# A change to a kernel

A Trainium2 kernel in raw Bass. Each change is traced through the code before it is run; then its result is given, and at the end why.

## The inputs

From the reference program:

~~~python
D_MODEL = 1024
BATCH = 1
SEQ = 512
DEPTH = 2
HEAD_DIM = 64
N_HEADS = 16
D_MIX = N_HEADS * HEAD_DIM
N_HEADS_A = 8
N_KV_A = 2
WINDOW = 128
N_HEADS_B = 4
MOBA_BLOCK = 256
MOBA_TOPK = 3
N_HEADS_C = 4
C_KV_LATENT = 128
N_IDX_HEADS = 4
IDX_DIM = 64
DSA_TOPK = 256
D_FF = 2816
N_BUCKETS = 32
MAX_DISTANCE = 128
RMS_EPS = 1e-6
Q_BLOCK = 128
A_Q = N_HEADS_A * HEAD_DIM
A_KV = N_KV_A * HEAD_DIM
B_QKV = N_HEADS_B * HEAD_DIM
C_Q = N_HEADS_C * HEAD_DIM
C_QIDX = N_IDX_HEADS * IDX_DIM
COL_SIZES = (A_Q, A_KV, A_KV, B_QKV, B_QKV, B_QKV, C_Q, C_KV_LATENT, C_QIDX, IDX_DIM, N_IDX_HEADS)
D_IN = A_Q + 2 * A_KV + 3 * B_QKV + C_Q + C_KV_LATENT + C_QIDX + IDX_DIM + N_IDX_HEADS
N_A_LAYERS = DEPTH // 2
N_B_LAYERS = DEPTH - N_A_LAYERS
A_HEADS = 8
A_HEAD_DIM = D_MODEL // A_HEADS // 2
B_HEADS = 16
B_HEAD_DIM = D_MODEL // B_HEADS
CONV_WIDTH = 3
SUBLN_EPS = 1e-5
NEG_INF = -1e30
_drawn_inputs = setup_inputs
def setup_inputs(seed=0):
    out = dict(first_inputs(seed))
    for name, value in second_inputs(seed + 1).items():
        if name != "x":
            out[name + "_2"] = value
    return out
def setup_inputs(seed=0):
    import zlib
    import numpy as np
    out = dict(_drawn_inputs(seed))
    spreads = {}
    factors = {'a_lam_q1_2': 3.794, 'a_lam_k1_2': 3.22, 'b_f_2': 25.896, 'b_norm_pre_2': 6.304}
    for name, (base, spread) in spreads.items():
        noise = np.random.default_rng([zlib.crc32(name.encode()), seed]).standard_normal(out[name].shape)
        drawn = base * np.exp(spread * noise) if base else spread * noise
        out[name] = __import__('jax').numpy.asarray(drawn.astype(out[name].dtype))
    for name, factor in factors.items():
        out[name] = (out[name] * factor).astype(out[name].dtype)
    return out
~~~

## The kernel

This version passes the check below. Parts that the changes do not touch are left out, as marked.

~~~python
import math
from contextlib import ExitStack
import numpy as np
import concourse.bass as bass
from concourse import mybir
T, D, F, P = 512, 1024, 2816, 128
DEPTH, HD = 2, 64
KT, NT = D // P, T // P
FB = F // P
HALVES = 2
FH = FB // HALVES
BUCKETS, MAX_DIST, WINDOW = 32, 128, 128
D_IN, D_KVF = 2244, 2064
HA, HB, HC, HI = 8, 4, 4, 4
TOPK = T // 4
SCALE = HD ** -0.5
# ... lines 17 to 19 left out
NEAR = 2 * P
# ... lines 21 to 23 left out
QA, KA, VA, QB, KB, VB, QC, CKV, QI, KI = 0, 4, 5, 6, 8, 10, 12, 14, 15, 17
W_IN_ORDER = [KI, QI, QI + 1, CKV] + list(range(CKV))
KI_COLS = D_IN - KI * P
# ... lines 27 to 31 left out
def kind(name):
    return "ffn" if name[:3] == "ffn" else name.split("_")[0]
# ... lines 34 to 37 left out
SLOT_AT = {0: 0, 1: T, 3: 2 * T - P, 2: 2 * T}
# ... lines 39 to 48 left out
def program(nc, A, out, stages):
    f32, f32r = mybir.dt.float32, mybir.dt.float32r
    ALU, ACT, AX = mybir.AluOpType, mybir.ActivationFunctionType, mybir.AxisListType
    DS = bass.ds
    UNIT, BASE = [], {}
    UNITS = {
# ... lines 55 to 66 left out
    XT_USES = KT // 2
    pre_norms = [n for n in stages if n != "final"]
    PRE = {}
    for n in pre_norms:
        PRE[n] = len(PRE)
        if n == "fox":
            PRE["fox_q"] = len(PRE)
    STAT, ROOT, POOL_SUM, SQ_FIRST, X_FIRST, NEXT = {}, {}, {}, {}, {}, {}
    squares = 0
    for a, b in zip(stages, stages[1:]):
        NEXT[a] = b
    CHAINED = ("diff", "conv_0", "fox", "conv_1")
    SQUARED = ("ffn1_0",) + CHAINED
    for n in stages:
        STAT[n], ROOT[n] = len(STAT), len(ROOT)
# ... lines 82 to 88 left out
        if n in MIX:
            STAT["ckv_" + n], ROOT["ckv_" + n] = len(STAT), len(ROOT)
            SQ_FIRST["ckv_" + n] = squares
            squares += 1
        if n in CHAINED:
# ... lines 94 to 100 stand in the diff
    JOB, HEAD, OUTB, VT_FIRST = {}, {}, {}, {}
    jobs = heads = turned = 0
    for n in stages:
# ... lines 104 to 107 left out
    FF = {n: FB * i for i, n in enumerate(n for n in stages if n[:3] in ("ffn", "con"))}
    CV = {n: FB * i for i, n in enumerate(n for n in stages if n[:4] == "conv")}
    ctx = ExitStack()
    with ctx:
# ... lines 112 to 117 left out
        def put(name, shape, at=None, dt=f32):
            size = 4 * int(np.prod(shape[1:]))
            return nc.alloc_sbuf_tensor_at(name, shape, dt, offset=room(size) if at is None else at)
        def sem(name):
            return ctx.enter_context(nc.semaphore(name))
        xres = put("xres", [P, KT, T])
        h_hi, h_lo = (put(n, [P, KT, T], dt=f32r) for n in ("h_hi", "h_lo"))
        raw = [put(f"w_raw{i}", [P, FH, P]) for i in range(2)]
        w_hi = [put(f"w_hi{i}", [P, FH, P], dt=f32r) for i in range(2)]
        w_lo = [put(f"w_lo{i}", [P, FH, P], dt=f32r) for i in range(2)]
# ... lines 128 to 134 left out
        big_at = room(4 * 24 * T)
        act_hi = put("act_hi", [P, FH, T], big_at, f32r)
        act_lo = put("act_lo", [P, FH, T], big_at + 4 * FH * T, f32r)
        proj = put("proj", [P, 24, T], big_at)
        pen_bias = [put(f"pen_bias{i}", [P, PACK], big_at + 4 * (18 * T + i * PACK)) for i in range(2)]
        val_at = room(4 * 8 * T)
        v_win = put("v_win", [P, NT, P], val_at)
        v_blk = put("v_blk", [P, NT, 2 * P], val_at + 4 * T)
        v_sp = put("v_sp", [P, NT, HD], val_at + 4 * 3 * T)
        k_swap = put("k_swap", [P, T], val_at + 4 * 4 * T)
        k_idx = put("k_idx", [P, T], val_at + 4 * 6 * T)
# ... lines 146 to 152 stand in the diff
        third = put("probs2", [P, PACK], score_at)
        in_proj = put("probs2_mix", [P, PACK], big_at + 4 * CKV * T)
        PROBS = {"mix": pair + [in_proj], "fox": pair + [third],
# ... lines 156 to 162 left out
        tap_v = put("tap_v", [P, T], prob_at + 8 * T)
        prod = put("prod", [P, T], prob_at + 12 * T)
        scaled_g, scaled_v = put("scaled_g", [P, T], prob_at + 16 * T), put("scaled_v", [P, T], score_at)
        norm_t = [put(f"norm_t{i}", [P, T], prob_at + 4 * i * T) for i in range(4)]
# ... lines 167 to 173 stand in the diff
        probs_t = put("probs_t", [P, PACK], turned_at)
        rstd2 = put("rstd2", [P, T], turned_at)
        v_sp_t = put("v_sp_t", [P, T], big_at + 4 * 23 * T)
        ssq, rms, rstd = put("ssq", [P, T]), put("rms", [P, T]), put("rstd", [P, T])
        ident, ones = put("ident", [P, P]), put("ones", [P, P])
        gain_rows, gains = put("gain_rows", [P, P], turned_at), put("gains", [P, P])
        conv_rows = [put(f"conv_rows{i}", [4 * FB, P], turned_at + 4 * P * (1 + i)) for i in range(4)]
        conv = put("conv", [P, DEPTH, 4, 2 * FB])
# ... lines 182 to 192 left out
        spare = put("spare", [P, 1])
        eps_c, sub_eps, mean_p = put("eps_c", [P, 1]), put("sub_eps", [P, 1]), put("mean_p", [P, P])
# ... lines 195 to 199 left out
        brow_d = [nc.dram_tensor(f"bias_rows{i}", [8, P, SPAN], f32, kind="Internal") for i in range(3)]
        bank = [ctx.enter_context(nc.psum_tensor(f"bank{i}", [P, T], f32)) for i in range(8)]
        FIRST = {BASE[n] + i: bank[3 + (BASE[n] + i) % 2] for n in stages if n != "final" for i in range(2)}
# ... lines 203 to 208 stand in the diff
        raw_full = [sem("raw_full0"), sem("raw_full1")]
        hi_ready, lo_ready = sem("hi_ready"), sem("lo_ready")
        mm_done = sem("mm_done")
        bank_free = [sem("bank_free0"), sem("bank_free1")]
        consts, x_in, x_turned = sem("consts"), sem("x_in"), sem("x_turned")
        gains_in, rows_in, gains_turned, rows_turned, rows_out = (
            sem("gains_in"), sem("rows_in"), sem("gains_turned"), sem("rows_turned"), sem("rows_out"))
        small_in = sem("small_in")
        tab_mm, tab_row, tab_dram, tab_back = sem("tab_mm"), sem("tab_row"), sem("tab_dram"), sem("tab_back")
        ssq_ready, pool_step = sem("ssq_ready"), sem("pool_step")
        sq_ready, h_used = sem("sq_ready"), sem("h_used")
# ... lines 220 to 225 stand in the diff
        idxw_turned, dots_ready, rel_ready, score_ready = (sem("idxw_turned"), sem("dots_ready"), sem("rel_ready"),
                                                           sem("score_ready"))
        score_masked, pen_ready, penb_ready = sem("score_masked"), sem("pen_ready"), sem("penb_ready")
        ckvn_ready, kvup_done, kv_ready = sem("ckvn_ready"), sem("kvup_done"), sem("kv_ready")
        vt_turned, vt_ready = sem("vt_turned"), sem("vt_ready")
        s_ready, s_biased, p_ready, sink_ready = sem("s_ready"), sem("s_biased"), sem("p_ready"), sem("sink_ready")
        sinkin_ready = sem("sinkin_ready")
        pn_ready, pt_turned = sem("pn_ready"), sem("pt_turned")
        pt_act, pt_dve, pv_done = sem("pt_act"), sem("pt_dve"), sem("pv_done")
        ohi_ready, o_ready, o_sq = sem("ohi_ready"), sem("o_ready"), sem("o_sq")
# ... lines 236 to 240 left out
        y_turned, y_out, stored = sem("y_turned"), sem("y_out"), sem("stored")
        dve_step = sem("dve_step")
        def wait_evacuated(eng, c, j=0):
            eng.wait_ge(bank_free[c % 2], XT_USES + c // 2 + 1 + j)
# ... lines 245 to 285 left out
        gain_at, at = {}, 0
# ... lines 287 to 290 left out
        def gain(name, l, k):
            return gains[:, gain_at[name, l] + k:gain_at[name, l] + k + 1]
        PRE_GAIN = {"ffn1_0": ("ffn1_norm", 0), "mix_0": ("mix_norm", 0), "ffn2_0": ("ffn2_norm", 0),
                    "ffn1_1": ("ffn1_norm", 1), "mix_1": ("mix_norm", 1), "ffn2_1": ("ffn2_norm", 1),
                    "final": ("final_norm", 0), "diff": ("a_norm_pre_2", 0), "conv_0": ("ffn_norm_pre_2", 0),
                    "fox": ("kv_norm_2", 0), "fox_q": ("b_norm_pre_2", 0), "conv_1": ("ffn_norm_pre_2", 1)}
# ... lines 297 to 301 left out
        out_units = {n: BASE[n] + len(UNITS[kind(n)]) - KT for n in stages}
        BEFORE = {b: a for a, b in NEXT.items()} | {stages[0]: None}
        FOLLOW = {a: b for a, b in NEXT.items() if b not in CHAINED and b != "final"}
        LAST_USE = {n: (BASE["fox"] + 2 * KT if n == "fox_q" else out_units[BEFORE[n]] + KT - 1) for n in USED if n != "fox_q" or "fox" in BASE}
        SQUARES = {n: (proj if n == "ffn1_0" else acc) for n in SQUARED}
        CONV_FF = {n: sum(FB for m in stages[:i] if kind(m) == "conv") for i, n in enumerate(stages)}
        def wait_x(eng, stage, k):
            if stage is None:
                eng.wait_ge(bank_free[k % 2], k // 2 + 1)
            elif stage in X_FIRST:
                eng.wait_ge(x_done, X_FIRST[stage] + k + 1)
            else:
                wait_evacuated(eng, out_units[stage] + k)
        block = ctx.enter_context(nc.Block())
        @block.sync
        def _(sp):
# ... lines 318 to 369 left out
            for name in stages:
# ... lines 371 to 389 left out
                    columns(c + 1 + 3 * KT, kview(A["b_w_o_2"], 0), KT)
                elif kind(name) == "conv":
                    w = kview(A["ffn_w_in_2"], l)
# ... lines 393 to 399 stand in the diff
            steps = [0]
            def chain(ins):
                steps[0] += 1
                ins.then_inc(pool_step, 1)
# ... lines 404 to 413 left out
            def sum_squares(wait_block, src, n=KT):
                for k in range(n):
                    wait_block(k)
                    if k == 0:
                        chain(nc.gpsimd.tensor_tensor(ssq[:, :], src[:, k, :], src[:, k, :], ALU.mult))
                        continue
                    chain(nc.gpsimd.tensor_tensor(psq[:, :], src[:, k, :], src[:, k, :], ALU.mult))
                    add = nc.gpsimd.tensor_tensor(ssq[:, :], ssq[:, :], psq[:, :], ALU.add)
                    if k < n - 1:
                        chain(add)
                    else:
                        add.then_inc(ssq_ready, 1)
# ... lines 426 to 454 left out
            for name in stages:
# ... lines 456 to 478 left out
                if name == "fox":
# ... lines 480 to 487 left out
                    for h in range(16):
                        row, col = 32 * (h % 4), h // 4
                        for n, part in enumerate(fparts):
                            to, r = (decay_q, row + n) if n < 2 else (decay_k, row + n)
                            pool.dma_start(to[r:r + 1, col, :],
                                           part[FG_ROW + h:FG_ROW + h + 1, :]).then_inc(decay_in, 16)
# ... lines 494 to 503 stand in the diff
            def hi(c, j=0, also=None):
                if c >= len(UNIT):
                    return
                nk, cols = UNIT[c]
                if also is not None:
                    act.wait_ge(*also)
                if c >= 2:
                    act.wait_ge(mm_done, c - 1 + 2 * j)
                act.wait_ge(raw_full[c % 2], 16 * (c // 2 + 1) + 16 * j)
                nc.scalar.activation(w_hi[c % 2][:, 0:nk, 0:cols], raw[c % 2][:, 0:nk, 0:cols],
                                     ACT.Copy).then_inc(hi_ready, 1)
            def root(name, n):
                nc.scalar.activation(spare[:, :], eps_c[:, :], ACT.Sqrt)
                if ROOT[name]:
                    act.wait_ge(rstd_ready, ROOT[name])
                act.wait_ge(sum_ready, STAT[name] + 1)
                nc.scalar.activation(rms[:, :], STATB[:, :], ACT.Sqrt, bias=eps_c[:, 0:1],
                                     scale=1.0 / n).then_inc(rms_ready, 1)
            def h_high(name, k):
                g, l = PRE_GAIN[name]
                if name != "fox_q":
                    wait_x(act, BEFORE[name], k)
                if name in USED:
                    if k < KT - 1:
                        act.wait_ge(h_used, USED[name] + k + 1)
# ... lines 529 to 534 stand in the diff
                    nc.scalar.activation(SQUARES[name][:, k, :], xres[:, k, :], ACT.Square).then_inc(sq_ready, 1)
# ... lines 536 to 545 stand in the diff
                    for k in range(KT - 1):
                        h_high(follow, k)
                hi(c + KT + 1)
                if follow:
                    h_high(follow, KT - 1)
# ... lines 551 to 570 left out
            def conv_ff(name):
# ... lines 572 to 575 left out
                for hf in range(HALVES):
# ... lines 577 to 599 left out
                    pair(0, first=True)
                    with act.Fori(1, FH - 1) as j:
                        pair(j)
# ... lines 603 to 609 stand in the diff
                    w = dst.shape[2]
                    nc.scalar.activation(dst, TURN[g % 2][:, 0:NT * w].rearrange("p (b w) -> p b w", w=w),
                                         ACT.Copy).then_inc(vt_ready, 1)
# ... lines 613 to 692 left out
            def channel_rows():
                act.wait_ge(rows_turned, 1 + 2 * DEPTH)
                nc.scalar.activation(g_few[:, :], bank[7][:, 4 * T // 5:4 * T // 5 + DEPTH + 1], ACT.Copy).then_inc(rows_out, 1)
                for i in range(2 * DEPTH):
                    nc.scalar.activation(conv[:, i // 2, 2 * (i % 2):2 * (i % 2) + 2, :],
                                         bank[7][:, 4 * FB * i:4 * FB * (i + 1)].rearrange("p (c j) -> p c j", c=2),
                                         ACT.Copy).then_inc(rows_out, 1)
                for r, (_, _, heads) in enumerate(TABLES):
                    for a, w in ((0, T), (1, P)):
                        act.wait_ge(tab_mm, 2 * r + a + 1)
                        nc.scalar.activation(brow[r][0:heads, T * a:T * a + w], bank[5 + a][0:heads, 0:w],
                                             ACT.Copy).then_inc(tab_row, 1)
                act.wait_ge(lam_ready, 1)
# ... lines 706 to 712 stand in the diff
                    continue
                hi(c + 2)
                if name in SQUARED:
                    hi(c + 3)
# ... lines 717 to 723 left out
                elif kind(name) == "mix":
                    l = MIX[name]
                    for i, cb in enumerate(W_IN_ORDER):
# ... lines 727 to 748 left out
                        if i == 14:
# ... lines 750 to 752 left out
                            nc.scalar.activation(v_sp_t[HD:P, :], OUT[HD:P, :], ACT.Copy).then_inc(kv_ready, 1)
                    turn_values(name, [v_win[:, :, :], v_blk[:, :, 0:P], v_blk[:, :, P:2 * P], v_sp[:, :, :]])
                    attention(name)
                    down_parts(c + 18, name)
                elif kind(name) == "diff":
                    for i in range(2, 3 * KT):
# ... lines 759 to 765 stand in the diff
                        if i >= 2:
                            hi(c + i + 2)
                        if i == 4:
                            wait_evacuated(act, c)
                            nc.scalar.activation(z, z, ACT.Identity, bias=bf_col[FG_ROW:FG_ROW + 16, :],
                                                 scale=1.0).then_inc(fg_act, 1)
# ... lines 772 to 774 left out
                            nc.scalar.activation(e, e, ACT.Exp, scale=-1.0).then_inc(fg_act, 1)
                        if i == 6:
                            act.wait_ge(fg_one, 1)
                            nc.scalar.activation(cq, u, ACT.Ln).then_inc(fg_act, 1)
                        if i == 2 * KT - 1:
                            for k in range(KT):
# ... lines 781 to 797 stand in the diff
            steps = [0]
            def mark(ins):
                steps[0] += 1
                ins.then_inc(dve_step, 1)
                return steps[0]
            def chain(ins):
                dve.wait_ge(dve_step, mark(ins))
            def lo(c, j=0):
                if c >= len(UNIT):
                    return
                nk, cols = UNIT[c]
                dve.wait_ge(hi_ready, c + 1 + 2 * j)
                nc.vector.tensor_tensor(w_lo[c % 2][:, 0:nk, 0:cols], raw[c % 2][:, 0:nk, 0:cols],
                                        w_hi[c % 2][:, 0:nk, 0:cols].bitcast(f32), ALU.subtract).then_inc(lo_ready, 1)
            def invert(name):
                dve.wait_ge(rms_ready, ROOT[name] + 1)
                dst = rstd if name in BASE else rstd2
                nc.vector.reciprocal(dst[:, :], rms[:, :]).then_inc(rstd_ready, 1)
                dve.wait_ge(rstd_ready, ROOT[name] + 1)
            def h_low(name, k):
                g, l = PRE_GAIN[name]
# ... lines 819 to 836 stand in the diff
            def act_low(count, jj):
# ... lines 838 to 844 stand in the diff
                    dve.wait_ge(mm_done, c + 1 + 2 * j)
                    if how == "half":
                        ins = nc.vector.scalar_tensor_tensor(xres[:, DS(n, 1), :], got, 0.5, xres[:, DS(n, 1), :],
                                                             ALU.mult, ALU.add)
                    elif how == "add":
                        ins = nc.vector.tensor_tensor(xres[:, DS(n, 1), :], got, xres[:, DS(n, 1), :], ALU.add)
                    elif how == "set":
                        ins = nc.vector.tensor_scalar(acc[:, DS(n, 1), :], got, 1.0, None, ALU.mult)
                    else:
                        ins = nc.vector.tensor_tensor(acc[:, DS(n, 1), :], got, acc[:, DS(n, 1), :], ALU.add)
                    ins.then_inc(bank_free[b], 1)
                with dve.Fori(0, KT // 2 - 1) as j:
# ... lines 857 to 862 stand in the diff
                if follow:
                    for k in range(KT - 1):
                        h_low(follow, k)
                take(c + KT - 1, KT - 1)
                if follow:
                    h_low(follow, KT - 1)
                lo(c + KT + 1)
# ... lines 870 to 893 left out
            def conv_ff(name):
                l = int(name[-1])
                for hf in range(HALVES):
# ... lines 897 to 905 left out
                    def pair(j, first=False):
# ... lines 907 to 920 left out
                        if not first:
                            dve.wait_ge(act_ready, a0 + j)
                        dve.wait_ge(gelu_ready, cv + 1 + j)
                        nc.vector.tensor_tensor(prod[:, :], gated[:, :], tap_v[:, :], ALU.mult).then_inc(prod_ready, 1)
                    pair(0, first=True)
                    with dve.Fori(1, FH - 1) as j:
# ... lines 927 to 933 stand in the diff
                dve.wait_ge(rel_ready, 3 * l + t)
                chain(nc.vector.tensor_scalar(dst, rel[:, 0, 0:w], w_idx[:, t, 0:1], None, ALU.mult))
                for h in range(1, HI):
                    ins = nc.vector.scalar_tensor_tensor(dst, rel[:, h, 0:w], w_idx[:, t, h:h + 1], dst, ALU.mult, ALU.add)
                    if h < HI - 1:
                        chain(ins)
                ins.then_inc(score_ready, 1)
# ... lines 941 to 968 left out
                    nc.vector.tensor_tensor_reduce(biased[:, off(i):off(i) + w], SCORES[i][:, 0:w], job["bias"](i), -SCALE,
                                                   floor, ALU.add, ALU.min, nmax[:, g % 4, i:i + 1]).then_inc(s_biased, 1)
# ... lines 971 to 1085 left out
            for name in stages:
# ... lines 1087 to 1106 left out
                elif kind(name) == "mix":
                    l = MIX[name]
                    for i, cb in enumerate(W_IN_ORDER):
# ... lines 1110 to 1120 left out
                        if i == 9:
                            invert("ckv_" + name)
                            nc.vector.scalar_tensor_tensor(ckv_n[:, :], proj[:, CKV, :], g_ckv[:, l:l + 1], rstd2[:, :],
                                                           ALU.mult, ALU.mult).then_inc(ckvn_ready, 1)
# ... lines 1125 to 1128 left out
                elif kind(name) == "diff":
                    make_lambda()
                    for i in range(3 * KT):
                        divided(c + i, proj[:, i, :])
# ... lines 1133 to 1139 stand in the diff
                        if i == 0:
                            gates = slice(FG_ROW, FG_ROW + 16)
                            divided(c, z, 0, gates)
# ... lines 1143 to 1162 left out
                        if i == 11:
# ... lines 1164 to 1166 left out
                            chain(nc.vector.tensor_scalar(minus_high, high.bitcast(f32), -1.0, None, ALU.mult))
                            nc.vector.tensor_scalar(minus_low, low.bitcast(f32), -1.0, None, ALU.mult).then_inc(fg_ready, 1)
                        if i == 2 * KT - 1:
# ... lines 1170 to 1180 stand in the diff
                b = c % 2
                nk, cols = UNIT[c]
                pe.wait_ge(lo_ready, c + 1 + 2 * j)
                if c - 2 not in FIRST:
                    pe.wait_ge(bank_free[b], XT_USES + c // 2 + j)
                for k in range(nk):
                    pe.wait_ge(ready, count + k + 1)
                    for n, (w, x) in enumerate(((w_hi, x_hi), (w_hi, x_lo), (w_lo, x_hi))):
                        mm = nc.tensor.matmul(result(c)[0:cols, :], w[b][:, k, 0:cols], x[:, k, :],
# ... lines 1190 to 1193 left out
            def gemm_both(c, count):
                for s in range(2):
                    pe.wait_ge(lo_ready, c + s + 1)
                    pe.wait_ge(bank_free[(c + s) % 2], XT_USES + (c + s) // 2)
                for k in range(KT):
                    pe.wait_ge(h_ready, count + k + 1)
                    for s in range(2):
                        b = (c + s) % 2
                        cols = UNIT[c + s][1]
                        for n, (w, x) in enumerate(((w_hi, h_hi), (w_hi, h_lo), (w_lo, h_hi))):
                            mm = nc.tensor.matmul(result(c + s)[0:cols, :], w[b][:, k, 0:cols], x[:, k, :],
# ... lines 1205 to 1213 stand in the diff
                    stat_of_sums(name)
                    gemm(c + 1, h_hi, h_lo, h_ready, count)
            def gemm_pairs(c, n, x_hi, x_lo, ready, count, first=0):
                with pe.Fori(first, n // 2) as j:
                    for s in range(2):
                        gemm(c + 2 * first + s, x_hi, x_lo, ready, count, j - first if first else j)
            def stat_free(name):
                if name in ROOT and ROOT[name]:
                    pe.wait_ge(rms_ready, ROOT[name])
# ... lines 1223 to 1234 stand in the diff
                    pe.wait_ge(sq_ready, SQ_FIRST[name] + k + 1)
                    mm = nc.tensor.matmul(STATB[:, :], ones[:, :], b, start=(k == 0), stop=(k == len(blocks) - 1))
                mm.then_inc(sum_ready, 1)
            def turn_values(stage, groups):
                for g, (src, width, rows) in enumerate(groups):
                    if g >= 2:
                        pe.wait_ge(vt_ready, VT_FIRST[stage] + g - 1)
                    for b in range(NT):
                        mm = nc.tensor.transpose(TURN[g % 2][:, width * b:width * (b + 1)], src[:, P * b:P * (b + 1)],
# ... lines 1244 to 1354 left out
            for name in stages:
# ... lines 1356 to 1360 left out
                if kind(name) in ("ffn", "conv"):
                    for hf in range(HALVES):
                        if hf == 0:
                            first_units(name, c, h0)
                            if name == stages[0]:
                                channel_rows()
# ... lines 1367 to 1373 stand in the diff
                    for i in range(2, 8):
                        gemm(c + i, h_hi, h_lo, h_ready, h0)
                        if i == 3:
                            wait_evacuated(pe, c)
                            pe.wait_ge(shifted, 2 * l + 1)
                            for t in range(1, NT):
                                mm = nc.tensor.transpose(OUT[:, HI * (t - 1):HI * t], proj[HD:KI_COLS, KI, P * t:P * (t + 1)],
# ... lines 1381 to 1411 left out
                elif kind(name) == "diff":
                    first_units(name, c, h0)
                    gemm(c + 2, h_hi, h_lo, h_ready, h0)
                    gemm(c + 3, h_hi, h_lo, h_ready, h0)
                    gemm_pairs(c, 3 * KT, h_hi, h_lo, h_ready, h0, first=2)
                    wait_evacuated(pe, c + 3 * KT - 2)
# ... lines 1418 to 1424 stand in the diff
                    gemm(c + 3, h_hi, h_lo, h_ready, h0)
                    gemm_pairs(c + 4, 2 * KT - 4, h_hi, h_lo, h_ready, h0)
                    gemm(c + 2 * KT, h_hi, h_lo, h_ready, h0, release=True)
                    gemm_pairs(c + 1 + 2 * KT, KT, h_hi, h_lo, h_ready, KT * PRE["fox_q"])
                    wait_evacuated(pe, c + 3 * KT - 1)
                    wait_evacuated(pe, c + 3 * KT)
# ... lines 1431 to 1445 stand in the diff
_INS = ["x", "rel_bias_table", "ffn1_norm", "ffn1_w_gate", "ffn1_w_up", "ffn1_w_down", "mix_norm", "w_in", "attn_sinks",
        "kv_norm_c", "w_kv_up_c", "w_out", "ffn2_norm", "ffn2_w_gate", "ffn2_w_up", "ffn2_w_down", "final_norm",
# ... lines 1448 to 1465 left out
~~~

## The check

Each version is built for the chip and then run in the instruction-level simulator with its race detector on. The run must end, and the outputs must be finite and agree with the reference within bounds. A version can fail by a data race, a semaphore race, a deadlock, NaN or inf, wrong values, a read of memory that it has not written, or a refusal by the build. The simulator fills memory that was never written with NaN and refuses most reads of bytes that still belong to an earlier tile.

## Change 1, to the kernel above

~~~diff
--- before.py
+++ after.py
@@ -94,7 +94,7 @@
             STAT["post_" + n], ROOT["post_" + n] = len(STAT), len(ROOT)
             POOL_SUM["post_" + n] = len(POOL_SUM)
             SQ_FIRST["post_" + n] = squares
-            squares += 1
+            squares += 2
             X_FIRST[n] = KT * len(X_FIRST)
     T_FIRST = {n: KT * i for i, n in enumerate(n for n in stages if n in CHAINED)}
     USED = {n: (KT - 1) * i for i, n in enumerate(n for n in [m for m in stages if m[:4] == "ffn2"] + ["fox_q"])}
@@ -146,7 +146,7 @@
         k_sp = put("k_sp", [P, T], val_at + 4 * 7 * T)
         v_all = put("v_all", [P, NT, D], val_at)
         acc = put("acc", [P, KT, T], val_at)
-        xtok = put("xtok", [P, NT, D], val_at)
+        xtok, ytok = put("xtok", [P, NT, D], val_at), put("ytok", [P, NT, D], big_at)
         prob_at = room(2 * 4 * PACK)
         score_at = room(4 * PACK)
         pair = [put("probs0", [P, PACK], prob_at), put("probs1", [P, PACK], prob_at + 4 * PACK)]
@@ -167,7 +167,8 @@
         biased_at = room(4 * PACK)
         biased = put("biased", [P, PACK], biased_at)
         sq = [put(f"sq{i}", [P, T], biased_at + 4 * i * T) for i in range(2)]
-        psq = put("psq", [P, T], biased_at + 0)
+        sq_last = [sq[1], put("sq_last", [P, T], prob_at + 16 * T)]
+        psq = put("psq", [P, T], biased_at)
         fgate = [put(f"fgate{i}", [P, T], prob_at + 4 * i * T) for i in range(5)]
         fparts = [put(f"fparts{i}", [P, T], prob_at + 4 * at * T, f32r) for i, at in enumerate((0, 1, 2, 4))]
         turned_at = room(4 * PACK)
@@ -203,6 +204,9 @@
         def result(c):
             return FIRST.get(c, bank[c % 2])
         STATB, OUT = bank[2], bank[7]
+        HALF = [slice(0, T // 2), slice(T // 2, T)]
+        STAT_HALF = [STATB[:, HALF[0]], OUT[:, HALF[1]]]
+        EARLY_HALF = [bank[3], bank[4]]
         SCORES = [bank[0], bank[1], bank[3], bank[4]]
         DOTS = [bank[3], bank[4], bank[5], bank[6]]
         TURN = [bank[5], bank[6], bank[2]]
@@ -220,6 +224,9 @@
         sum_ready, rms_ready, rstd_ready = sem("sum_ready"), sem("rms_ready"), sem("rstd_ready")
         t_ready, hhi_ready, h_ready = sem("t_ready"), sem("hhi_ready"), sem("h_ready")
         x_done = sem("x_done")
+        half_done, half_taken = sem("half_done"), sem("half_taken")
+        sq_first, sum_first, rms_first, rstd_first = sem("sq_first"), sem("sum_first"), sem("rms_first"), sem("rstd_first")
+        t_first, x_first, hhi_first, h_first = sem("t_first"), sem("x_first"), sem("hhi_first"), sem("h_first")
         silu_ready, gate_ready, prod_ready, acthi_ready, act_ready = sem("silu_ready"), sem("gate_ready"), sem("prod_ready"), sem("acthi_ready"), sem("act_ready")
         gelu_ready, tap_ready, conv_step, conv_done = sem("gelu_ready"), sem("tap_ready"), sem("conv_step"), sem("conv_done")
         shifted = sem("shifted")
@@ -393,7 +400,7 @@
                     ff(name, w[:, :, 0:F], w[:, :, F:2 * F], kview(A["ffn_w_out_2"], l))
             for t in range(NT):
                 sp.wait_ge(y_out, 2 * t + 2)
-                sp.dma_start(out[0, P * t:P * (t + 1), :], xtok[:, t, :]).then_inc(stored, 16)
+                sp.dma_start(out[0, P * t:P * (t + 1), :], ytok[:, t, :]).then_inc(stored, 16)
             sp.wait_ge(stored, 16 * NT)
         @block.gpsimd
         def _(pool):
@@ -494,10 +501,15 @@
                     for v in range(N_HEADS[name]):
                         normalise(name, v)
                 if name in CHAINED:
-                    sum_squares(lambda k: wait_evacuated(pool, out_units[name] + k), acc, KT - 1)
-                    for k in range(KT):
-                        pool.wait_ge(t_ready, T_FIRST[name] + k + 1)
-                        nc.gpsimd.tensor_tensor(xres[:, k, :], xres[:, k, :], norm_t[k % 4][:, :], ALU.add).then_inc(x_done, 1)
+                    sum_squares(lambda k: wait_evacuated(pool, out_units[name] + k), acc, KT - 2)
+                    for half, tok in enumerate(HALF):
+                        for k in range(KT):
+                            if half == 0:
+                                pool.wait_ge(t_first, T_FIRST[name] + k + 1)
+                            else:
+                                pool.wait_ge(t_ready, T_FIRST[name] + k + 1)
+                            nc.gpsimd.tensor_tensor(xres[:, k, tok], xres[:, k, tok], norm_t[k % 4][:, tok],
+                                                    ALU.add).then_inc(x_done if half else x_first, 1)
                 before = name
         @block.scalar
         def _(act):
@@ -529,6 +541,51 @@
                     else:
                         act.wait_ge(mm_done, LAST_USE[name] + 1)
                 nc.scalar.activation(h_hi[:, k, :], xres[:, k, :], ACT.Copy, scale=gain(g, l, k)).then_inc(hhi_ready, 1)
+            def half_input(name, k, half):
+                g, l = PRE_GAIN[name]
+                tok = HALF[half]
+                if half == 0:
+                    act.wait_ge(x_first, T_FIRST[BEFORE[name]] + k + 1)
+                else:
+                    wait_x(act, BEFORE[name], k)
+                nc.scalar.activation(h_hi[:, k, tok], xres[:, k, tok], ACT.Copy,
+                                     scale=gain(g, l, k)).then_inc(hhi_ready if half else hhi_first, 1)
+                square = nc.scalar.activation(SQUARES[name][:, k, tok], xres[:, k, tok], ACT.Square)
+                if half:
+                    square.then_inc(sq_ready, 1)
+            def half_square(name, half, b):
+                if half == 0:
+                    act.wait_ge(half_taken, T_FIRST[name] // KT * 2 + b + 1)
+                else:
+                    wait_evacuated(act, out_units[name] + KT - 2 + b)
+                nc.scalar.activation(sq_last[b][:, HALF[half]], acc[:, KT - 2 + b, HALF[half]],
+                                     ACT.Square).then_inc(sq_ready if half else sq_first, 1)
+            def half_root(name, half):
+                if half == 0:
+                    act.wait_ge(rstd_ready, ROOT["post_" + name])
+                    act.wait_ge(sum_first, T_FIRST[name] // KT + 1)
+                else:
+                    act.wait_ge(sum_ready, STAT["post_" + name] + 1)
+                nc.scalar.activation(rms[:, HALF[half]], STAT_HALF[half], ACT.Sqrt, bias=eps_c[:, 0:1],
+                                     scale=1.0 / D).then_inc(rms_ready if half else rms_first, 1)
+            def finish(name):
+                c = out_units[name] + KT
+                nc.scalar.activation(spare[:, :], eps_c[:, :], ACT.Sqrt)
+                half_square(name, 0, 0)
+                half_square(name, 0, 1)
+                hi(c)
+                half_root(name, 0)
+                half_square(name, 1, 0)
+                hi(c + 1)
+                half_square(name, 1, 1)
+                if name not in NEXT:
+                    half_root(name, 1)
+                    return
+                for half in range(2):
+                    for k in range(KT):
+                        half_input(NEXT[name], k, half)
+                        if half == 0 and k == 2:
+                            half_root(name, 1)
             def squared_input(name):
                 for k in range(KT):
                     h_high(name, k)
@@ -536,10 +593,12 @@
             def act_high(jj):
                 nc.scalar.activation(act_hi[:, DS(jj, 1), :], prod[:, :].rearrange("p (o n) -> p o n", o=1),
                                      ACT.Copy).then_inc(acthi_ready, 1)
-            def down_parts(c, name):
+            def down_parts(c, name, halves=False):
                 with act.Fori(0, KT // 2 - 1) as j:
                     hi(c + 2, j)
                     hi(c + 3, j)
+                if halves:
+                    return
                 hi(c + KT)
                 follow = FOLLOW.get(name)
                 if follow:
@@ -603,7 +662,7 @@
                     pair(FH - 1)
                     act.wait_ge(prod_ready, cv + FH)
                     act_high(FH - 1)
-                    down_parts(c + 2 * FH, name if hf else None)
+                    down_parts(c + 2 * FH, None, halves=hf == 1)
             def turn_values(stage, groups):
                 for g, dst in enumerate(groups):
                     act.wait_ge(vt_turned, VT_FIRST[stage] + g + 1)
@@ -706,7 +765,7 @@
                 nc.scalar.activation(lam_e[:, :], lam_e[:, :], ACT.Exp).then_inc(lam_ready, 1)
             for name in stages:
                 c = BASE[name]
-                if name in CHAINED:
+                if name in CHAINED and BEFORE[name] not in CHAINED:
                     squared_input(name)
                 if name == "final":
                     root(name, D)
@@ -759,7 +818,7 @@
                         hi(c + i + 2)
                     turn_values(name, [v_all[:, :, P * g:P * (g + 1)] for g in range(KT)])
                     attention(name)
-                    down_parts(c + 3 * KT, None)
+                    down_parts(c + 3 * KT, None, halves=True)
                 elif kind(name) == "fox":
                     z, e, u, cq, ck = (t[FG_ROW:FG_ROW + 16, :] for t in fgate)
                     for i in range(1 + 3 * KT):
@@ -781,17 +840,15 @@
                                 h_high("fox_q", k)
                     turn_values(name, [v_all[:, :, P * g:P * (g + 1)] for g in range(KT)])
                     attention(name)
-                    down_parts(c + 1 + 3 * KT, None)
+                    down_parts(c + 1 + 3 * KT, None, halves=True)
                 elif kind(name) == "conv":
                     conv_ff(name)
                 if name in CHAINED:
-                    wait_evacuated(act, out_units[name] + KT - 1)
-                    nc.scalar.activation(sq[1][:, :], acc[:, KT - 1, :], ACT.Square).then_inc(sq_ready, 1)
-                    root("post_" + name, D)
+                    finish(name)
             for t in range(NT):
                 for a in range(2):
                     act.wait_ge(y_turned, 2 * t + a + 1)
-                    nc.scalar.activation(xtok[:, t, T * a:T * (a + 1)], bank[3 + 2 * (t % 2) + a][:, :],
+                    nc.scalar.activation(ytok[:, t, T * a:T * (a + 1)], bank[3 + 2 * (t % 2) + a][:, :],
                                          ACT.Copy).then_inc(y_out, 1)
         @block.vector
         def _(dve):
@@ -819,18 +876,64 @@
                 dve.wait_ge(hhi_ready, KT * PRE[name] + k + 1)
                 nc.vector.scalar_tensor_tensor(h_lo[:, k, :], xres[:, k, :], gain(g, l, k), h_hi[:, k, :].bitcast(f32),
                                                ALU.mult, ALU.subtract).then_inc(h_ready, 1)
-            def post(name):
+            def half_low(name, k, half):
+                g, l = PRE_GAIN[name]
+                tok = HALF[half]
+                if half == 0:
+                    dve.wait_ge(hhi_first, T_FIRST[BEFORE[name]] + k + 1)
+                else:
+                    dve.wait_ge(hhi_ready, KT * PRE[name] + k + 1)
+                nc.vector.scalar_tensor_tensor(h_lo[:, k, tok], xres[:, k, tok], gain(g, l, k), h_hi[:, k, tok].bitcast(f32),
+                                               ALU.mult, ALU.subtract).then_inc(h_ready if half else h_first, 1)
+            def half_take(name, how, half, b):
+                c = out_units[name] + KT - 2 + b
+                at = acc[:, KT - 2 + b, HALF[half]]
+                if half == 0:
+                    dve.wait_ge(half_done, T_FIRST[name] // KT * 2 + b + 1)
+                    got = EARLY_HALF[b][:, HALF[0]]
+                else:
+                    dve.wait_ge(mm_done, c + 1)
+                    got = bank[c % 2][:, HALF[1]]
+                if how == "set":
+                    ins = nc.vector.tensor_scalar(at, got, 1.0, None, ALU.mult)
+                else:
+                    ins = nc.vector.tensor_tensor(at, got, at, ALU.add)
+                ins.then_inc(bank_free[c % 2] if half else half_taken, 1)
+            def half_invert(name, half):
+                if half == 0:
+                    dve.wait_ge(rms_first, T_FIRST[name] // KT + 1)
+                    nc.vector.reciprocal(rstd2[:, HALF[0]], rms[:, HALF[0]]).then_inc(rstd_first, 1)
+                    dve.wait_ge(rstd_first, T_FIRST[name] // KT + 1)
+                else:
+                    root = ROOT["post_" + name] + 1
+                    dve.wait_ge(rms_ready, root)
+                    nc.vector.reciprocal(rstd2[:, HALF[1]], rms[:, HALF[1]]).then_inc(rstd_ready, 1)
+                    dve.wait_ge(rstd_ready, root)
+            def post(name, how):
                 g, l = POST_GAIN[name]
-                invert("post_" + name)
+                c = out_units[name] + KT
+                half_take(name, how, 0, 0)
+                half_take(name, how, 0, 1)
+                half_take(name, how, 1, 0)
+                lo(c)
+                half_invert(name, 0)
                 lag = 2
-                for k in range(KT + lag):
-                    if k < KT:
-                        if k >= 4:
-                            dve.wait_ge(x_done, X_FIRST[name] + k - 3)
-                        nc.vector.scalar_tensor_tensor(norm_t[k % 4][:, :], acc[:, k, :], gain(g, l, k), rstd2[:, :],
-                                                       ALU.mult, ALU.mult).then_inc(t_ready, 1)
-                    if k >= lag and name in NEXT:
-                        h_low(NEXT[name], k - lag)
+                for half, tok in enumerate(HALF):
+                    for k in range(KT + lag):
+                        if k < KT:
+                            if k >= 4 and half == 0:
+                                dve.wait_ge(x_first, T_FIRST[name] + k - 3)
+                            elif k >= 4:
+                                dve.wait_ge(x_done, X_FIRST[name] + k - 3)
+                            nc.vector.scalar_tensor_tensor(norm_t[k % 4][:, tok], acc[:, k, tok], gain(g, l, k), rstd2[:, tok],
+                                                           ALU.mult, ALU.mult).then_inc(t_ready if half else t_first, 1)
+                        if half == 0 and k == 1:
+                            half_take(name, how, 1, 1)
+                            lo(c + 1)
+                        if k >= lag and name in NEXT:
+                            half_low(NEXT[name], k - lag, half)
+                        if half == 0 and k == 5:
+                            half_invert(name, 1)
             def divided(c, dst, j=0, rows=slice(0, P)):
                 dve.wait_ge(mm_done, c + 1 + 2 * j)
                 nc.vector.tensor_tensor(dst, result(c)[rows, :], rstd[rows, :], ALU.mult).then_inc(bank_free[c % 2], 1)
@@ -838,7 +941,7 @@
                 dve.wait_ge(acthi_ready, count)
                 nc.vector.tensor_tensor(act_lo[:, DS(jj, 1), :], prod[:, :].rearrange("p (o n) -> p o n", o=1),
                                         act_hi[:, DS(jj, 1), :].bitcast(f32), ALU.subtract).then_inc(act_ready, 1)
-            def output_gemm(c, how, name):
+            def output_gemm(c, how, name, halves=False):
                 def take(c, n, j=0):
                     b = c % 2
                     got = bank[b][:, :].rearrange("p (o n) -> p o n", o=1)
@@ -857,6 +960,8 @@
                     for s in range(2):
                         take(c + s, 2 * j + s, j)
                         lo(c + 2 + s, j)
+                if halves:
+                    return
                 follow = FOLLOW.get(name)
                 take(c + KT - 2, KT - 2)
                 lo(c + KT)
@@ -927,7 +1032,7 @@
                         pair(j)
                     pair(FH - 1)
                     act_low(a0 + FH, FH - 1)
-                    output_gemm(c + 2 * FH, "set" if hf == 0 else "sum", None)
+                    output_gemm(c + 2 * FH, "set" if hf == 0 else "sum", None, halves=hf == 1)
             def index_scores(name, t):
                 l, w = MIX[name], P * (t + 1)
                 dst = score[:, off(t):off(t + 1)]
@@ -1133,7 +1238,7 @@
                         if i >= 2:
                             lo(c + i + 2)
                     attention(name)
-                    output_gemm(c + 3 * KT, "set", None)
+                    output_gemm(c + 3 * KT, "set", None, halves=True)
                 elif kind(name) == "fox":
                     z, e, u, cq, ck = (t[FG_ROW:FG_ROW + 16, :] for t in fgate)
                     for i in range(1 + 3 * KT):
@@ -1170,11 +1275,11 @@
                             for k in range(KT):
                                 h_low("fox_q", k)
                     attention(name)
-                    output_gemm(c + 1 + 3 * KT, "set", None)
+                    output_gemm(c + 1 + 3 * KT, "set", None, halves=True)
                 elif kind(name) == "conv":
                     conv_ff(name)
                 if name in CHAINED:
-                    post(name)
+                    post(name, "sum" if kind(name) == "conv" else "set")
         @block.tensor
         def _(pe):
             def gemm(c, x_hi, x_lo, ready, count, j=0, release=False):
@@ -1205,9 +1310,64 @@
                                                   start=(k == 0 and n == 0), stop=(k == KT - 1 and n == 2))
                         if k == KT - 1:
                             mm.then_inc(mm_done, 1)
+            def gemm_halves(name, c, count):
+                before = BEFORE[name]
+                for s in range(2):
+                    pe.wait_ge(lo_ready, c + s + 1)
+                pe.wait_ge(half_taken, T_FIRST[before] // KT * 2 + 2)
+                for half, tok in enumerate(HALF):
+                    for k in range(KT):
+                        if half == 0:
+                            pe.wait_ge(h_first, T_FIRST[before] + k + 1)
+                        else:
+                            pe.wait_ge(h_ready, count + k + 1)
+                        for s in range(2):
+                            b = (c + s) % 2
+                            cols = UNIT[c + s][1]
+                            for n, (w, x) in enumerate(((w_hi, h_hi), (w_hi, h_lo), (w_lo, h_hi))):
+                                mm = nc.tensor.matmul(result(c + s)[0:cols, tok], w[b][:, k, 0:cols], x[:, k, tok],
+                                                      start=(k == 0 and n == 0), stop=(k == KT - 1 and n == 2))
+                            if half and k == KT - 1:
+                                mm.then_inc(mm_done, 1)
+            def half_stat(name, half):
+                if half == 0:
+                    stat_free("post_" + name)
+                    pe.wait_ge(ssq_ready, POOL_SUM["post_" + name] + 1)
+                nc.tensor.matmul(STAT_HALF[half], ones[:, :], ssq[:, HALF[half]], start=True, stop=False)
+                for b in range(2):
+                    if half == 0:
+                        pe.wait_ge(sq_first, T_FIRST[name] // KT * 2 + b + 1)
+                    else:
+                        pe.wait_ge(sq_ready, SQ_FIRST["post_" + name] + b + 1)
+                    mm = nc.tensor.matmul(STAT_HALF[half], ones[:, :], sq_last[b][:, HALF[half]], start=False, stop=(b == 1))
+                mm.then_inc(sum_ready if half else sum_first, 1)
+            def finish(name, x_hi, x_lo, ready, count):
+                c = out_units[name]
+                nk = UNIT[c][0]
+                gemm_pairs(c, KT - 2, x_hi, x_lo, ready, count)
+                for half, tok in enumerate(HALF):
+                    for s in range(2):
+                        u = c + KT - 2 + s
+                        if half == 0:
+                            pe.wait_ge(lo_ready, u + 1)
+                        else:
+                            pe.wait_ge(bank_free[u % 2], XT_USES + u // 2)
+                        dst = bank[u % 2][:, tok] if half else EARLY_HALF[s][:, tok]
+                        for k in range(nk):
+                            pe.wait_ge(ready, count + k + 1)
+                            for n, (w, x) in enumerate(((w_hi, x_hi), (w_hi, x_lo), (w_lo, x_hi))):
+                                mm = nc.tensor.matmul(dst, w[u % 2][:, k, :], x[:, k, tok],
+                                                      start=(k == 0 and n == 0), stop=(k == nk - 1 and n == 2))
+                        mm.then_inc(mm_done if half else half_done, 1)
+                        if (half, s) == (1, 0):
+                            half_stat(name, 0)
+                half_stat(name, 1)
             def first_units(name, c, count):
                 if name in SQUARED:
-                    gemm_both(c, count)
+                    if BEFORE[name] in CHAINED:
+                        gemm_halves(name, c, count)
+                    else:
+                        gemm_both(c, count)
                     stat_of_squares(name, [SQUARES[name][:, k, :] for k in range(KT)])
                 else:
                     gemm(c, h_hi, h_lo, h_ready, count)
@@ -1223,12 +1383,7 @@
             def stat_of_sums(name):
                 stat_free(name)
                 pe.wait_ge(ssq_ready, POOL_SUM[name] + 1)
-                alone = name not in SQ_FIRST
-                mm = nc.tensor.matmul(STATB[:, :], ones[:, :], ssq[:, :], start=True, stop=alone)
-                if not alone:
-                    pe.wait_ge(sq_ready, SQ_FIRST[name] + 1)
-                    mm = nc.tensor.matmul(STATB[:, :], ones[:, :], sq[1][:, :], start=False, stop=True)
-                mm.then_inc(sum_ready, 1)
+                nc.tensor.matmul(STATB[:, :], ones[:, :], ssq[:, :], start=True, stop=True).then_inc(sum_ready, 1)
             def stat_of_squares(name, blocks):
                 stat_free(name)
                 for k, b in enumerate(blocks):
@@ -1367,7 +1522,10 @@
                             gemm(c + 2, h_hi, h_lo, h_ready, h0)
                             gemm(c + 3, h_hi, h_lo, h_ready, h0)
                         gemm_pairs(c + 30 * hf, 2 * FH, h_hi, h_lo, h_ready, h0, first=0 if hf else 2)
-                        gemm_pairs(c + 30 * hf + 2 * FH, KT, act_hi, act_lo, act_ready, FF[name] + FH * hf)
+                        if hf and name in CHAINED:
+                            finish(name, act_hi, act_lo, act_ready, FF[name] + FH * hf)
+                        else:
+                            gemm_pairs(c + 30 * hf + 2 * FH, KT, act_hi, act_lo, act_ready, FF[name] + FH * hf)
                 elif kind(name) == "mix":
                     l = MIX[name]
                     first_units(name, c, h0)
@@ -1418,7 +1576,7 @@
                     wait_evacuated(pe, c + 3 * KT - 1)
                     turn_values(name, [(proj[:, 2 * KT + g, :], P, slice(0, P)) for g in range(KT)])
                     attention(name)
-                    gemm_pairs(c + 3 * KT, KT, h_hi, h_lo, o_ready, OUTB[name])
+                    finish(name, h_hi, h_lo, o_ready, OUTB[name])
                 elif kind(name) == "fox":
                     first_units(name, c, h0)
                     gemm(c + 2, h_hi, h_lo, h_ready, h0)
@@ -1431,15 +1589,16 @@
                     turn_values(name, [(proj[:, KT + g, :], P, slice(0, P)) for g in range(KT)])
                     pe.wait_ge(decay_in, 16 * 64)
                     attention(name)
-                    gemm_pairs(c + 1 + 3 * KT, KT, h_hi, h_lo, o_ready, OUTB[name])
-                if name in CHAINED:
-                    stat_of_sums("post_" + name)
+                    finish(name, h_hi, h_lo, o_ready, OUTB[name])
             for t in range(NT):
                 for a in range(2):
                     if t >= 2:
                         pe.wait_ge(y_out, 2 * (t - 2) + a + 1)
                     for k in range(4 * a, 4 * a + 4):
-                        wait_x(pe, stages[-1] if stages else None, k)
+                        if stages[-1] in CHAINED and t < NT // 2:
+                            pe.wait_ge(x_first, T_FIRST[stages[-1]] + k + 1)
+                        else:
+                            wait_x(pe, stages[-1], k)
                         mm = nc.tensor.transpose(bank[3 + 2 * (t % 2) + a][:, P * (k % 4):P * (k % 4 + 1)],
                                                  xres[:, k, P * t:P * (t + 1)], ident[:, :])
                     mm.then_inc(y_turned, 1)
~~~

### Trace

1. The hunks in order.
   - `squares += 2`: `SQ_FIRST` of everything after a chained post norm.
   - `ytok` at `big_at`, beside `xtok` at `val_at`.
   - `sq_last`: `sq[1]`, and a new block at `prob_at + 16 * T`.
   - `HALF`, `STAT_HALF` (bank 2 columns 0:256, bank 7 columns 256:512), `EARLY_HALF` (banks 3, 4).
   - Ten semaphores.
   - SP stores from `ytok`.
   - Pool sums 6 blocks, then adds the residual by halves.
   - ACT: `half_input`, `half_square`, `half_root`, `finish`; `down_parts` can return early; in the stage loop, `squared_input` only for a chained stage after an unchained one; copies into `ytok`.
   - DVE: `half_low`, `half_take`, `half_invert`, new `post`; `output_gemm` can return early.
   - PE: `gemm_halves`, `half_stat`, `finish`; `stat_of_sums` loses its second matmul; early output transposes.

2. Counts. `sq_ready` receives two increments from `half_square(name, 1, b)`, then eight from `half_input(..., 1)`. `half_stat` waits for `SQ_FIRST["post_"]+1` and `+2`; `squares += 2` moves the next stage's base by two. ACT issues both half-1 squares before any `half_input`, so the numbering holds. `ssq_ready`: with n = 6 the k = 5 add increments once. `x_first`, `t_first`, `hhi_first` and `h_first` gain 8 per chained stage and are waited from `T_FIRST`; for the second stage the base is 8. `half_done`, `half_taken` and `sq_first` gain 2, waited from `T_FIRST // KT * 2`. The last chained stage gives no `h_first`, but nothing follows it. Each of these semaphores has one producing engine, so no foreign increment meets a wait.

3. Units. For conv, `out_units` must equal `c + 30 + 22 = c + 52`, with 60 units less 8 in the stage: equal. `gemm_pairs(c, 6, ...)` does units 0 to 5; the DVE `Fori` takes 0 to 5 and makes `lo` for 2 to 7; the ACT `Fori` makes `hi` for 2 to 7. The early returns drop `hi(c+8)`, `hi(c+9)`, two takes and two `lo`; `finish` and `post` supply all six, with c already moved by 8. `bank_free` is incremented once for units 6 and 7, in the half-1 takes only. Closed.

4. Deadlock? Let o be the first output unit.
   - PE half 0: needs `lo_ready` o+7, o+8 and increments `half_done` twice. Half 1, s = 0: unit o+4 evacuated, then `mm_done` o+7.
   - DVE takes both early halves, then unit 6's second half, then `lo(o+8)`, which needs ACT `hi(o+8)`. ACT reaches it after two squares that need only `half_taken`; its `mm_done` wait is c-1 = o+7, met.
   - PE `half_stat(0)` needs `ssq_ready` (six evacuated blocks) and `sq_first`: met. `half_root(0)` then frees `half_invert(0)`.
   - PE half 1, s = 1 gives `mm_done` o+8. ACT squares block 6, runs `hi(o+9)`, then waits for unit 7's eviction, done by DVE at k = 1 of half 0 after two norm writes that need nothing more. `lo(o+9)` finds `hi` issued.
   - k = 2: `half_low(0)` needs `half_input(0)`, behind that square: met. k = 5: `half_low(3)` needs `half_input(3)`, behind `half_root(1)`, which needs PE `half_stat(1)` and both squares: no DVE dependence left. Then `half_invert(1)` runs.
   - k = 4 to 7 wait for `x_first` at base + k - 3, Pool's k-4 add, available. Half 1 repeats with `x_done`.
   No cycle. With no `NEXT`, ACT runs `half_root(1)` and returns; DVE skips `half_low`. Closed.

5. Does `gemm_halves` lose a needed bank wait? The old `gemm_both` waited for `bank_free` of c-2 and c-1. Now only `half_taken` is waited, which protects banks 3 and 4, where `result(c+s)` lies through `FIRST`. The later `gemm(c+2)` skips its wait because c is in `FIRST`, and writes bank c % 2, last holding unit c-2's half 1. That eviction precedes `wait_evacuated` in `half_square(1, b)`, then `sq_ready`, `half_stat(1)`, `rms_ready`, norms, `x_done`, `hhi_ready` and the `h_ready` PE waits for in half 1. Ordered by semaphores.

6. PSUM groups and collisions. The Trainium skill's PSUM page says `first_mm` clears the bits of the whole bank on the 32-partition quadrants the matmul writes, so two open groups that both use it in one bank × quadrant break. In `gemm_halves` the half-0 group closes at k = 7 before half 1 starts; the two s groups are in different banks. `finish` completes each group before the next. The statistic halves use separate banks, so ACT may read bank 2 while PE writes bank 7. DVE reads bank 3 while PE fills 4, then PE fills 0 and 1. Before `finish` writes banks 3 and 4, it has waited for every `o_ready` or `act_ready` block, downstream of the score and first-unit reads. Bank 2's next write follows `stat_free`. Closed on the printed lines.

7. Overwrite of `h_hi`, which diff and fox also use as output-GEMM input. Half-0 columns are last read in PE half 0; `half_input` half 0 waits on `x_first`, downstream of `sum_first`, issued later on PE, whose matmuls complete in order. Half 1 is downstream of `sum_ready`, after all output matmuls. `half_low` follows the corresponding `h_hi` write.

8. Overwrite of `acc`. `half_input` squares into `acc[:, k, tok]` after `x_first` or `x_done`, hence after the norm read of that half. Pool's squares of blocks 0 to 5 precede `ssq_ready`. Is the half-0 square, with no increment, visible to `stat_of_squares`? ACT is strict FIFO per the PSUM page, and the eight half-0 squares precede every half-1 square whose completion increments. Closed with slight reliance on in-order completion.

9. DVE same-engine reads. The VectorE page warns that back-to-back read-after-write is unsafe without a wait. `rstd2` is guarded by own-semaphore waits after each reciprocal. The early taken `acc` half returns through `half_taken`, ACT, PE and `rms_first`; the late half through `bank_free`, `sq_ready` and `rms_ready`. `rms` halves are disjoint, and `half_root(0)` waits for the previous `rstd_ready`.

10. `sq_last[1]` lies 16T to 20T bytes into the `prob_at` room; `norm_t` ends at 16T, so they do not meet. It shares bytes with `scaled_g` and part of `probs1`. ACT writes it after `half_taken`, downstream of PE output matmuls and thus of those readers. Its half-1 columns are written before PE reads them, separately from half 0. `fparts[3]` shares the address, but PE waited for `decay_in` before fox attention.

11. Output. For t = 0, 1 the columns are 0:256, exactly `HALF[0]`, and `x_first` is the right wait; t = 2, 3 take `x_done`. `ytok` spans 16384 bytes from `big_at`, inside `act_hi` (22528). PE's reads of `act_hi` precede its transposes in order and ACT copies after `y_turned`. DVE's half-1 reads of `acc` no longer meet the output copy. SP waits for `y_out` and reads the same name.

12. Operand legality: Pool touches only SBUF, DVE takes at most one PSUM input, the new half-width matmuls write fp32 into PSUM, 256 columns each. SBUF is reused, so no room grows.

13. Nothing found fails. The riskiest new access is `gemm(c+2)` writing bank 0 or 1 without a direct eviction wait, closed by `pe.wait_ge(h_ready, count + k + 1)` through the chain in step 5. Hidden attention and conv lines leave some doubt; the forecast is a pass.

Verdict before the run: it passes the check (chance of passing: 84 in 100).

### Result

The version passed the check.

## Why change 1 passed

A near version failed with a data race:

~~~text
RaceCondition: Single-core race (core 0)
READ(acc_76) without proper synchronization with prior op WRITE(xtok_77) which is Activation instruction #1591, but this READ is only synchronized with Activation instructions through #1590.
Prior Instruction I-4987 : ACT Activation wait:S[y_turned]>=1 out=[dt.float32@xtok_77_set:[[4096, 128], [1, 512]]] in=[dt.float32@bank3_set:[[512, 128], [1, 512]], 0, 1, 0] func=ActivationFunctionType.Copy  update:S[y_out]++1
[cut]
~~~

From that version to this one:

~~~diff
--- before.py
+++ after.py
@@ -147,5 +147,5 @@
         v_all = put("v_all", [P, NT, D], val_at)
         acc = put("acc", [P, KT, T], val_at)
-        xtok = put("xtok", [P, NT, D], val_at)
+        xtok, ytok = put("xtok", [P, NT, D], val_at), put("ytok", [P, NT, D], big_at)
         prob_at = room(2 * 4 * PACK)
         score_at = room(4 * PACK)
@@ -401,5 +401,5 @@
             for t in range(NT):
                 sp.wait_ge(y_out, 2 * t + 2)
-                sp.dma_start(out[0, P * t:P * (t + 1), :], xtok[:, t, :]).then_inc(stored, 16)
+                sp.dma_start(out[0, P * t:P * (t + 1), :], ytok[:, t, :]).then_inc(stored, 16)
             sp.wait_ge(stored, 16 * NT)
         @block.gpsimd
@@ -849,5 +849,5 @@
                 for a in range(2):
                     act.wait_ge(y_turned, 2 * t + a + 1)
-                    nc.scalar.activation(xtok[:, t, T * a:T * (a + 1)], bank[3 + 2 * (t % 2) + a][:, :],
+                    nc.scalar.activation(ytok[:, t, T * a:T * (a + 1)], bank[3 + 2 * (t % 2) + a][:, :],
                                          ACT.Copy).then_inc(y_out, 1)
         @block.vector
~~~

The easiest break is the early output. For `t < NT // 2` the transposes wait only for `x_first`, so ACT's output copy can run while DVE's half-1 norms still read `acc[:, k, tok]`. In the near version that copy went to `xtok`, which shares `val_at` with `acc`. The message names that overlap: an ACT Copy into `xtok` after `y_turned` 1 (t = 0, a = 0, 512 columns, exactly the bytes of `acc[:, 0, :]`), against a READ of `acc` synchronized only through instruction #1590, one short of the write. The reading engine is not printed; it is likely the DVE norm of block 0, half 1.

This version writes `ytok` at `big_at`, and SP stores from `ytok`. Those 16384 bytes lie inside `act_hi` (22528 bytes). PE reads `act_hi` in `finish` before it issues the transposes, and ACT copies only after `y_turned`.

Before the change, `xtok` was safe because `wait_x` required `x_done`: blocks 0 to 3 before block 0 was overwritten, all eight before the rest. Each `x_done` follows the full-width norm read of its block. The deciding rule comes from the code, confirmed by the message: bytes that another engine reads may be overwritten only after a wait that covers their last reader. `x_first` covers only the first half.

On a chip. No chip run of this version is shown, and a pass in the simulator leaves that open.

The trace in hindsight. The forecast was right. Step 11 decided it: it saw that `ytok` sits in `act_hi`, that PE finishes reading there before its transposes, and that DVE's half-1 reads of `acc` "no longer meet the output copy". Step 13 named another access as riskiest; step 5 closes that one through `h_ready`. In step 10, "part of `probs1`" rests on `PACK`, whose value is left out, and step 6 leans on attention lines not printed. The pass settles these doubts for the simulator only, including step 8's reliance on in-order completion.

To carry over. When the first half of a result is let through on an earlier semaphore, check whether its output buffer shares bytes with a buffer whose second half is still being read. The wait that used to cover the whole read may now cover only half.
